# A change to a kernel

A Trainium2 kernel in raw Bass. Each change is traced through the code before it is run; then its result is given, and at the end why.

## The inputs

From the reference program:

~~~python
D_MODEL = 1024
BATCH = 1
SEQ = 2048
DEPTH = 1
MEM_LEN = 256
SB_HEADS = 4
SB_HEAD_DIM = 128
SB_WIDTH = SB_HEADS * SB_HEAD_DIM
Q_BLOCK = 128
POOL_WINDOWS = (2, 4, 8, 16)
POOL_GROUPS = 4
POOL_GROUP_DIM = 128
POOL_WIDTH = POOL_GROUPS * POOL_GROUP_DIM
LRU_BLOCKS = 8
LRU_BLOCK_DIM = 64
LRU_WIDTH = LRU_BLOCKS * LRU_BLOCK_DIM
CONV_WIDTH = 4
LRU_C = 8.0
XA_HEADS = 4
XA_HEAD_DIM = 128
XA_WIDTH = XA_HEADS * XA_HEAD_DIM
N_BRANCH = 4
BRANCH_WIDTH = 512
DN_ALPHA = (2 * DEPTH) ** 0.25
DN_BETA = (8 * DEPTH) ** -0.25
LN_EPS = 1e-5
SPLIT_SIZES = (SB_WIDTH, SB_WIDTH, SB_WIDTH, SB_WIDTH, POOL_WIDTH, POOL_WIDTH, LRU_WIDTH, LRU_WIDTH, XA_WIDTH, XA_WIDTH, N_BRANCH * D_MODEL)
IN_WIDTH = 10 * 512 + N_BRANCH * D_MODEL
kernel_name = 'hybrid_stickbreak_pool_rglru_memxattn'
_drawn_inputs = setup_inputs
def setup_inputs(seed: int = 0) -> dict:
    key = jax.random.key(seed)
    ks = jax.random.split(key, 20)
    f32 = jnp.float32
    nrm = lambda k, shape, fan_in, mult=1.0: jax.random.normal(k, shape, f32) * (fan_in ** -0.5) * mult
    x = jax.random.normal(ks[0], (BATCH, SEQ, D_MODEL), f32)
    mem = jax.random.normal(ks[1], (BATCH, MEM_LEN, D_MODEL), f32)
    w_in = nrm(ks[2], (DEPTH, D_MODEL, IN_WIDTH), D_MODEL)
    w_pool = nrm(ks[3], (DEPTH, POOL_GROUPS, POOL_GROUP_DIM, POOL_GROUP_DIM), POOL_GROUP_DIM)
    pool_scale = 1.0 + 0.02 * jax.random.normal(ks[4], (DEPTH, POOL_WIDTH), f32)
    conv_w = nrm(ks[5], (DEPTH, CONV_WIDTH, LRU_WIDTH), CONV_WIDTH)
    conv_b = 0.01 * jax.random.normal(ks[6], (DEPTH, LRU_WIDTH), f32)
    w_rg = nrm(ks[7], (DEPTH, LRU_BLOCKS, LRU_BLOCK_DIM, LRU_BLOCK_DIM), LRU_BLOCK_DIM)
    b_rg = 0.01 * jax.random.normal(ks[8], (DEPTH, LRU_WIDTH), f32)
    w_ig = nrm(ks[9], (DEPTH, LRU_BLOCKS, LRU_BLOCK_DIM, LRU_BLOCK_DIM), LRU_BLOCK_DIM)
    b_ig = 0.01 * jax.random.normal(ks[10], (DEPTH, LRU_WIDTH), f32)
    a_c = jax.random.uniform(ks[11], (DEPTH, LRU_WIDTH), f32, minval=0.9, maxval=0.999)
    sig = a_c ** (1.0 / LRU_C)
    lru_L = jnp.log(sig) - jnp.log1p(-sig)
    w_mem_kv = nrm(ks[12], (DEPTH, D_MODEL, 2 * XA_WIDTH), D_MODEL)
    w_branch = nrm(ks[13], (DEPTH, N_BRANCH, BRANCH_WIDTH, D_MODEL), BRANCH_WIDTH, DN_BETA)
    w_out = nrm(ks[14], (DEPTH, D_MODEL, D_MODEL), D_MODEL, DN_BETA)
    ln_g = 1.0 + 0.02 * jax.random.normal(ks[15], (DEPTH, D_MODEL), f32)
    ln_b = 0.02 * jax.random.normal(ks[16], (DEPTH, D_MODEL), f32)
    return {'x': x, 'mem': mem, 'w_in': w_in, 'w_pool': w_pool, 'pool_scale': pool_scale,
            'conv_w': conv_w, 'conv_b': conv_b, 'w_rg': w_rg, 'b_rg': b_rg, 'w_ig': w_ig, 'b_ig': b_ig,
            'lru_L': lru_L, 'w_mem_kv': w_mem_kv, 'w_branch': w_branch, 'w_out': w_out,
            'ln_g': ln_g, 'ln_b': ln_b}
def setup_inputs(seed=0):
    import zlib
    import numpy as np
    out = dict(_drawn_inputs(seed))
    spreads = {}
    factors = {'mem': 6.048,
     'pool_scale': 200.0,
     'conv_b': 200.0,
     'b_rg': 200.0,
     'b_ig': 200.0,
     'w_mem_kv': 5.701,
     'ln_g': 23.431,
     'ln_b': 23.421,
     'conv_w': 25.984,
     'w_rg': 64.0,
     'w_ig': 37.592,
     'lru_L': 44.536}
    for name, (base, spread) in spreads.items():
        noise = np.random.default_rng([zlib.crc32(name.encode()), seed]).standard_normal(out[name].shape)
        drawn = base * np.exp(spread * noise) if base else spread * noise
        out[name] = __import__('jax').numpy.asarray(drawn.astype(out[name].dtype))
    for name, factor in factors.items():
        out[name] = (out[name] * factor).astype(out[name].dtype)
    return out
~~~

## The kernel

This version passes the check below. Parts that the changes do not touch are left out, as marked.

~~~python
from contextlib import ExitStack
import concourse.bass as bass
from concourse import mybir
F32 = mybir.dt.float32
F32R = mybir.dt.float32r
ALU = mybir.AluOpType
ACT = mybir.ActivationFunctionType
AX_X = mybir.AxisListType.X
P = 128
SEQ = 2048
D = 1024
MEM = 256
HALVES = 2
T = SEQ // HALVES
C = 512
NC = T // C
KD = D // P
HEADS = 4
KB = HEADS
NB = 4
FT = D // P
# ... lines 22 to 55 left out
def wait_if(engine, semaphore, count):
    if count > 0:
        engine.wait_ge(semaphore, count)
# ... lines 59 to 75 left out
    g0 = half * PAIRS
# ... lines 77 to 88 left out
def build(nc, xt, xrow, memt, w8, w4, wgate, wpool, prm, cst, ln_g, ln_b, out):
    with ExitStack() as ctx:
        base = (nc.sbuf_base + 31) // 32 * 32
        KIB = 1024
        def at(name, kib, shape, dt=F32):
            return nc.alloc_sbuf_tensor_at(name, [P] + shape, dt, offset=base + int(kib * KIB))
        def sem(name):
            return ctx.enter_context(nc.semaphore(name))
        XBH = [at(f"XBH{b}", 8 * PLACE[b], [2, C], F32R) for b in range(NU)]
        XBL = [at(f"XBL{b}", 8 * PLACE[b] + 4, [2, C], F32R) for b in range(NU)]
# ... lines 99 to 103 left out
        R = 148
        RC = R + 71.25
# ... lines 106 to 116 left out
        PRM = at("PRM", RC + 2.25, [KB, P_ALL])
# ... lines 118 to 120 left out
        SM = at("SM", RC + 2.78125, [32])
# ... lines 122 to 138 left out
        GT = [ST[1], ST[2], ST[0], at("GT3", R + 28, [T])]
        YH = [at(f"YH{h}", R + k, [T], F32R) for h, k in enumerate((40, 44, 32, 36))]
        MB = [at(f"MB{i}", R + 60.25 + 4 * i, [T]) for i in range(2)]
        PS = [at(f"PS{i}", R + 32 + 4.0625 * i, [HALO + T]) for i in range(2)]
        PLH = at("PLH", R + 40.125, [T], F32R)
        PLL = at("PLL", R + 44.125, [T], F32R)
# ... lines 145 to 147 left out
        WPH = at("WPH", R + 2, [HEADS, P], F32R)
        WPL = at("WPL", R + 28, [HEADS, P], F32R)
        LI = [at(f"LI{i}", R + k, [T]) for i, k in enumerate((0, 32))]
        LR = [at(f"LR{i}", R + k, [T]) for i, k in enumerate((28, 52.03125))]
        XC = [at(f"XC{i}", R + 32 + 4 * i, [T]) for i in range(2)]
        XCH = at("XCH", R + 40, [T], F32R)
        XCL = at("XCL", R + 44, [T], F32R)
        LU = at("LU", R + 48, [4 + T])
        LG = [at(f"LG{i}", R + 52.03125 + 4 * i, [T]) for i in range(2)]
        LA, LT = at("LA", R + 60.03125, [T]), at("LT", R + 64.03125, [T])
        WGR = at("WGR", R + 68.25, [2, P])
        WGH = at("WGH", R + 69.25, [2, P], F32R)
# ... lines 160 to 171 stand in the diff
        ML = [at(f"ML{i}", 104 + 4 * i, [KD, P], F32R) for i in range(2)]
        LNG = at("LNG", R + 28, [D])
        LNB = at("LNB", R + 16, [D])
        RES = [at(f"RES{i}", R + k, [D]) for i, k in enumerate((20, 64.25, 24))]
        OR = [at(f"OR{i}", k, [KD, P]) for i, k in enumerate((112, 116, 120, 134, 124, 138, 128, 142))]
        XRAW = [at(f"XRAW{j}", R + 32 + 8 * j, [2, T]) for j in range(KD // 2)]
        CRAW = at("CRAW", 96, [C_ALL])
# ... lines 179 to 192 stand in the diff
        Z0, Z1, JX, ACC, OB = bank("Z0"), bank("Z1"), bank("JX"), bank("ACC"), bank("OB")
        ZB = [Z0, Z1, JX]
        BR = [[Z0, Z1], [ACC, OB]]
        KBANK = [ACC, OB, JX, J[2]]
        ROWS = J + [JX, Z0, Z1, ACC, OB]
        w_raw, w_hi, s_raw = [sem(f"w_raw{i}") for i in range(2)], sem("w_hi"), sem("s_raw")
        a_lo, s_lo, t_lo = sem("a_lo"), sem("s_lo"), sem("t_lo")
        pr_done, cp_done, ad_done = sem("pr_done"), sem("cp_done"), sem("ad_done")
        x_in, t_raw, x_hi, x_lo = [sem(f"x_in{i}") for i in range(KD // 2)], sem("t_raw"), sem("x_hi"), sem("x_lo")
        big_raw = [sem(f"big_raw{k}") for k in range(FT)]
        c_in, c_made, exp_l, small = sem("c_in"), sem("c_made"), sem("exp_l"), sem("small")
        m_in = [sem(f"m_in{i}") for i in range(2)]
        mk_hi, mk_kept = sem("mk_hi"), sem("mk_kept")
        mk_done, mk_free, mv_done, mv_free = sem("mk_done"), sem("mk_free"), sem("mv_done"), sem("mv_free")
        q_kept, k_kept, v_kept, y_kept = sem("q_kept"), sem("k_kept"), sem("v_kept"), sem("y_kept")
        k_hi, k_lo, q_in, q_hi, q_lo = sem("k_hi"), sem("k_lo"), sem("q_in"), sem("q_hi"), sem("q_lo")
        k_in, v_in = [sem(f"k_in{i}") for i in range(NK)], [sem(f"v_in{i}") for i in range(NV)]
        y_back = sem("y_back")
        v_tr, v_blk, never_made = sem("v_tr"), sem("v_blk"), sem("never_made")
        z_done, abs_done, exp_done, ln_done = sem("z_done"), sem("abs_done"), sem("exp_done"), sem("ln_done")
        p_done, p_masked, p_hi, p_lo = sem("p_done"), sem("p_masked"), sem("p_hi"), sem("p_lo")
        m_done, m_masked, acc_done = sem("m_done"), sem("m_masked"), sem("acc_done")
        arg_done, w_done, pv_done = sem("arg_done"), sem("w_done"), sem("pv_done")
        sig, sil, y_f, y_hi, y_lo = sem("sig"), sem("sil"), sem("y_f"), sem("y_hi"), sem("y_lo")
        b_raw, b_hi, b_lo = [sem(f"b_raw{i}") for i in range(2)], sem("b_hi"), sem("b_lo")
        branch_done, gate_sig, mu_done, merged = sem("branch_done"), sem("gate_sig"), sem("mu_done"), sem("merged")
        m_kept, mb_in, m_back = [sem(f"m_kept{i}") for i in range(2)], [sem(f"mb_in{i}") for i in range(2)], sem("m_back")
        pw_in, pw_hi, pw_lo = sem("pw_in"), sem("pw_hi"), sem("pw_lo")
        pl_f, pl_hi, pl_lo, mix_done = sem("pl_f"), sem("pl_hi"), sem("pl_lo"), sem("mix_done")
        gw_in, gw_hi, gw_lo = sem("gw_in"), sem("gw_hi"), sem("gw_lo")
        xc_act, xc_f, xc_lo = sem("xc_act"), sem("xc_f"), sem("xc_lo")
# ... lines 224 to 230 stand in the diff
        mt_hi, mt_lod, mt_lop = sem("mt_hi"), sem("mt_lod"), sem("mt_lop")
        row_done, row_free, stat_done = sem("row_done"), sem("row_free"), sem("stat_done")
        xr_in, ln_in, var_done, std_done = [sem(f"xr_in{i}") for i in range(3)], sem("ln_in"), sem("var_done"), sem("std_done")
        inv_done, scaled, o_ready, o_rest = sem("inv_done"), sem("scaled"), sem("o_ready"), sem("o_rest")
        o_out = [sem(f"o_out{i}") for i in range(3)]
# ... lines 236 to 239 left out
        def y_count(half, n, h=KB):
            return half * NB * KB * NC + (n * KB + h) * NC
        def f_count(half, n, f=FT):
            return (half * NB + n) * FT + f
        def add_count(half, n, f=FT):
            return (half * (NB - 1) + n - 1) * FT + f
        def wait_kept(engine, half, n, f):
            engine.wait_ge(m_kept[f % 2], 16 * (half * 14 + n * 4 + f // 2 + 1))
# ... lines 248 to 270 left out
        def _(sp):
# ... lines 272 to 327 left out
            def pair(g, after={}):
                for i in range(PIECES):
                    piece(g, i)
                    if i in after:
                        after[i]()
# ... lines 333 to 352 left out
            def load_merged(half, n, f):
                if f < 2:
                    wait_kept(sp, half, n - 1, f + 6)
                elif n == NB - 1 and f - 2 >= KEPT:
                    sp.wait_ge(merged, add_count(half, n, f - 1))
# ... lines 358 to 360 left out
            def keep_merged(half, n, f):
                if n:
                    sp.wait_ge(merged, add_count(half, n, f + 1))
# ... lines 364 to 379 left out
            def load_memory_keys(half, h):
                if h:
                    sp.wait_ge(sc_done, 4 * (half * HEADS + h))
                else:
                    sp.wait_ge(gates_done, 2 * HEADS * (half + 1))
                for i in range(2):
                    sp.dma_start(KM[i][:].bitcast(F32), km_keep[i, :, h * MEM:(h + 1) * MEM]).then_inc(km_back, 16)
            def load_memory_values(half, h):
                if h:
# ... lines 389 to 395 stand in the diff
                    if n == 2:
                        sp.wait_ge(y_f, y_count(half, 2))
                    elif n == 3:
                        sp.wait_ge(xo_done, NC * HEADS * (half + 1))
# ... lines 400 to 410 left out
                else:
                    def first_weights():
# ... lines 413 to 416 left out
                        else:
                            sp.wait_ge(sc_done, 4 * HEADS * (half + 1))
                        load_b(half, n, 0)
                    pair(g0, {8: first_weights})
                pair(g0 + 1, {7: first_sums, 9: lambda: load_b(half, n, 1)})
# ... lines 422 to 428 stand in the diff
                    exchange(half, n, 6)
# ... lines 430 to 463 left out
                load_x(0, j)
# ... lines 465 to 475 stand in the diff
                if r == HALVES * TB - 1:
                    sp.wait_ge(o_rest, 1)
# ... lines 478 to 490 stand in the diff
                        load_k(half, first_step(half, 0) + s)
# ... lines 492 to 494 left out
                merge(half, 0)
# ... lines 496 to 502 stand in the diff
                sp.wait_ge(branch_done, f_count(half, NB - 1))
# ... lines 504 to 509 left out
                sp.wait_ge(merged, add_count(half, NB - 1))
# ... lines 511 to 530 left out
        def _(pe):
            def pass3(to, w, x, first):
                (wh, wl), (xh, xl) = w, x
                nc.tensor.matmul(to, wh, xh, start=first, stop=True, skip_group_check=True)
                nc.tensor.matmul(to, wh, xl, start=False, stop=True, skip_group_check=True)
                return nc.tensor.matmul(to, wl, xh, start=False, stop=True, skip_group_check=True)
            def block_product(to, w, w0, b, first):
                for k in range(2):
                    mm = pass3(to[:], (w[0][:, w0 + k, :], w[1][:, w0 + k, :]), (XBH[b][:, k, :], XBL[b][:, k, :]),
# ... lines 540 to 542 left out
            def piece(g, i):
# ... lines 544 to 574 left out
                mm = block_product(to, w, w0 + i % 2 * 2, i, i in (0, 2, 4, 12))
# ... lines 576 to 579 left out
            def turn(g, part):
# ... lines 581 to 586 left out
                for j in range(4):
                    mm = nc.tensor.transpose(c[:, j * P:(j + 1) * P], v[:, (4 * part + j) * P:(4 * part + j + 1) * P],
                                             IDENT[:])
                mm.then_inc(v_tr, 1)
            def pair(g, inside={}):
                for i in range(PIECES):
                    if i in inside:
                        inside[i]()
                    piece(g, i)
            for h in range(HEADS):
                pe.wait_ge(big_raw[h], 16)
                for k in range(KD):
                    if h == 0 and k % (KD // 2) == 0:
                        pe.wait_ge(m_in[2 * k // KD], 16)
                    mm = nc.tensor.matmul(KBANK[h][:, 0:MEM], MW[:, h, k, :], MRAW[:, k, :], start=k == 0,
                                          stop=k == KD - 1)
                mm.then_inc(mk_done, 1)
            def memory_all_values():
                for k in range(HEADS, MEM_TILES):
                    pe.wait_ge(big_raw[k], 16)
                for m in range(MEM // P):
                    to = BR[0][m][:].rearrange("p (h d) -> p h d", h=HEADS)
                    for k in range(KD):
                        mm = nc.tensor.matmul(to, MRAW[:, k, m * P:(m + 1) * P], MW[:, HEADS:, k, :], start=k == 0,
# ... lines 611 to 668 left out
            def branch(half, n, i):
                for p in range(2):
# ... lines 671 to 675 left out
                    for k in range(KB):
                        for m, (w, y) in enumerate(((BH, YH), (BH, YL), (BL, YH))):
                            for c in range(NC):
                                mm = nc.tensor.matmul(BR[p][c][:], w[p][:, k, :], y[k][:, c * C:(c + 1) * C],
                                                      start=(k == 0 and m == 0), stop=(k == KB - 1 and m == 2))
                    mm.then_inc(branch_done, 1)
            def merge(half, n, inside={}):
                g0 = half * PAIRS + (M0, M1, M2, M3)[n]
                if n:
                    pair(g0, inside)
                for i in range(1, 4):
                    pair(g0 + i)
                    branch(half, n, i - 1)
                branch(half, n, 3)
            def mixing(half, h):
# ... lines 691 to 694 left out
                for c in range(NC):
                    s = slice(c * C, (c + 1) * C)
                    mm = pass3([Z0, Z1][c][:], (WPH[:, h, :], WPL[:, h, :]), (PLH[:, s], PLL[:, s]), True)
                mm.then_inc(mix_done, 1)
            def gates(half, h):
# ... lines 700 to 705 left out
                for r in range(2):
                    for c in range(NC):
                        s = slice(c * C, (c + 1) * C)
                        mm = pass3(BR[r][c][:], (WGH[:, r, :], WGL[:, r, :]), (XCH[:, s], XCL[:, s]), True)
                    mm.then_inc(gates_done, 1)
            def memory_scores(half, h):
# ... lines 712 to 716 left out
                wait_if(pe, pt_done, 4 * hh)
                for c in range(NC):
                    if c:
                        wait_if(pe, y_f, y_count(half, 3, h))
                    for t in range(C // P):
                        q = slice(c * C + t * P, c * C + (t + 1) * P)
                        to = BR[c][t // 2][:, (t % 2) * MEM:(t % 2 + 1) * MEM]
                        mm = pass3(to, (XQH[:, q], XQL[:, q]), (KM[0][:], KM[1][:]), True)
                        if t % 2:
                            mm.then_inc(sc_done, 1)
            def memory_turned(half, h):
                hh = half * HEADS + h
                for c in range(NC):
                    pe.wait_ge(nm_done, 4 * (NC * hh + c + 1))
                    for m in range(MEM // P):
                        for t in range(C // P):
                            mm = nc.tensor.transpose(BR[c][m][:, t * P:(t + 1) * P], PR[c][:, t, m * P:(m + 1) * P],
                                                     IDENT[:])
                        mm.then_inc(tr_done, 1)
# ... lines 736 to 746 stand in the diff
                pair(g0, {} if half else {4: memory_all_values})
                pair(g0 + 1)
                for h in range(HEADS):
                    attention(half, h)
                merge(half, 0)
                for h in range(HEADS):
                    pair(g0 + POOL0 + h, {8: lambda: mixing(half, h - 1)} if h else {})
                merge(half, 1, {8: lambda: mixing(half, HEADS - 1)})
                for h in range(HEADS):
                    pair(g0 + LRU0 + h, {5: lambda: gates(half, h - 1)} if h else {})
                merge(half, 2, {5: lambda: gates(half, HEADS - 1)})
                for h in range(HEADS):
                    pair(g0 + XA0 + h, {9: lambda: memory_turned(half, h - 1),
                                        12: lambda: memory_values(half, h - 1)} if h else {})
                    memory_scores(half, h)
                merge(half, 3, {9: lambda: memory_turned(half, HEADS - 1), 12: lambda: memory_values(half, HEADS - 1)})
                def part_of(t, part, ks):
                    to = ROWS[(2 * t + part) % 8]
                    for k in ks:
                        mm = pass3(to[:], (MH[t % 2][:, k, :], ML[t % 2][:, k, :]), (WO[part][0][:, k, :],
# ... lines 767 to 798 left out
        def _(act):
# ... lines 800 to 814 left out
            def second_tile(g):
                act.wait_ge(w_raw[1], 16 * (g + 1))
                wait_if(act, pr_done, PRODUCTS * g)
                nc.scalar.copy(WH2[:], RAW[1][:, 4:8, :]).then_inc(w_hi, 1)
            def gates_read(half, n, f):
                if n:
                    act.wait_ge(merged, add_count(half, n, f) + 1)
                else:
                    act.wait_ge(mu_done, f_count(half, n, f) + 1)
            def room(g, p):
# ... lines 825 to 836 left out
                elif kind == "merge" and i >= 2:
                    gates_read(half, n, 2 * i + p - 4)
                elif kind == "merge" and n == 0:
# ... lines 840 to 843 left out
                        act.wait_ge(sil, half * NB * KB + HEADS)
                    elif p:
# ... lines 846 to 851 stand in the diff
                        act.wait_ge(y_f, y_count(half, 2, HEADS - 1))
                elif kind == "pool":
# ... lines 854 to 868 left out
                elif p == 0:
                    act.wait_ge(sc_done, 4 * (half * HEADS + i))
                elif i > 1:
                    act.wait_ge(sil, (half * NB + 3) * KB + i - 1)
            def shared(g, p, c, bank, made):
                act.wait_ge(pr_done, PRODUCTS * g + made)
                nc.scalar.copy(dest(g)[p][:, c * C:(c + 1) * C], J[(g + bank) % 2][:]).then_inc(cp_done, 1)
# ... lines 876 to 906 left out
            def pair(g, after={}):
                for i in range(PIECES):
                    piece(g, i)
                    if i in after:
                        after[i]()
# ... lines 912 to 946 left out
            for dst, col, n in ((IDENT, C_ID, P), (SUFFIX, C_SUF, P), (CARRY, C_CAR, P), (DIAG, C_DIAG, P)):
                nc.scalar.copy(dst[:], CRAW[:, col:col + n]).then_inc(c_made, 1)
            nc.scalar.copy(COUNT[:].rearrange("p a b -> p (a b)"), CRAW[:, C_CNT:C_ALL]).then_inc(c_made, 1)
# ... lines 950 to 973 left out
            def load_queries(half, h):
                act.wait_ge(q_kept, 16 * (half * HEADS + h + 1))
# ... lines 976 to 982 stand in the diff
            def split_queries(half, h):
# ... lines 984 to 1036 left out
            def merge(half, n, after={}):
                g0 = half * PAIRS + (M0, M1, M2, M3)[n]
                if n:
                    pair(g0, after)
                if n % 2 == 0:
                    table(SET_EXP_TANH)
                gate(g0, 0)
                if n == 2:
                    hooks = {3: lambda: (gate(g0, 1), split_y(half, n, (2, 3))),
                             7: lambda: (split_b(half, n, 0), split_b(half, n, 1))}
                else:
                    split_b(half, n, 0)
                    split_b(half, n, 1)
                    hooks = {3: lambda: (gate(g0, 1), split_y(half, n))}
                hooks[11] = lambda: gate(g0 + 1, 0)
                pair(g0 + 1, hooks)
                for i in range(2, 4):
                    gate(g0 + i - 1, 1)
                    split_b(half, n, 2 * i - 2)
                    split_b(half, n, 2 * i - 1)
                    pair(g0 + i, {11: lambda: gate(g0 + i, 0)})
                gate(g0 + 3, 1)
                if n == NB - 1:
                    for k in range(4):
                        split_out(half, k)
                split_b(half, n, 6)
                if n == NB - 1:
                    for k in range(4, 7):
                        split_out(half, k)
                split_b(half, n, 7)
                if n == NB - 1:
                    split_out(half, 7)
# ... lines 1069 to 1133 left out
            def memory_queries(half, h):
                act.wait_ge(ad_done, 4 * (half * PAIRS + XA0 + h) + 2)
                wait_if(act, sc_done, 4 * (half * HEADS + h))
                nc.scalar.mul(XQH[:], XQR[:], SCALE).then_inc(xq_hi, 1)
            def memory_weights(half, h):
                hh = half * HEADS + h
                wait_if(act, tr_done, 4 * hh)
                for c in range(NC):
                    act.wait_ge(mx_done, 2 * (NC * hh + c) + 2)
                    for t in range(C // P):
                        k = 16 * c + t
# ... lines 1145 to 1150 stand in the diff
                g0 = half * PAIRS
                if half:
# ... lines 1153 to 1155 left out
                              3: lambda: [unit_hi(half, u) for u in (12, 13)]})
                else:
# ... lines 1158 to 1165 stand in the diff
                        nc.scalar.activation(SM[:, KB:2 * KB], SM[:, 0:KB], ACT.Exp, scale=-1.0).then_inc(exp_l, 1)
                    pair(g0, {1: lambda: [unit_hi(half, u) for u in (10, 11, 6, 7)],
# ... lines 1168 to 1173 left out
                merge(half, 0)
# ... lines 1175 to 1177 left out
                merge(half, 1, {1: lambda: (pooled(half, HEADS - 1), pool_silu(half, HEADS - 1))})
                for h in range(HEADS):
                    hooks = {8: lambda: split_gate_weights(half, h), 9: lambda: first_tap(half, h),
                             11: lambda: convolved(half, h)}
                    if h:
                        hooks[5] = lambda: gate_values(half, h - 1)
                        hooks[11] = lambda: (decays(half, h - 1), convolved(half, h), root(half, h - 1))
                    pair(g0 + LRU0 + h, hooks)
                merge(half, 2, {5: lambda: gate_values(half, HEADS - 1), 9: lambda: decays(half, HEADS - 1),
                                12: lambda: (split_y(half, 2, (0, 1)), root(half, HEADS - 1))})
                for h in range(HEADS):
                    hooks = {9: lambda: memory_queries(half, h)}
# ... lines 1190 to 1197 stand in the diff
                    if t == 1:
                        act.wait_ge(wo_dve, half * 6 + 5)
                    if t >= 2:
                        act.wait_ge(row_done, 2 * (half * TB + t - 1))
                    nc.scalar.copy(MH[t % 2][:, ks, :], MERGED[:, ks, t * P:(t + 1) * P]).then_inc(mt_hi, 1)
# ... lines 1203 to 1236 left out
        def _(dve):
            chain = [0]
            def link(ins):
                chain[0] += 1
                ins.then_inc(small, 1)
                dve.wait_ge(small, chain[0])
            V_ = nc.vector
            def unit_lo(half, u):
                raw, hi, lo = unit(u)
                dve.wait_ge(x_hi, NU * half + HI_ORDER[half].index(u) + 1)
                if u not in PLAIN:
                    dve.wait_ge(t_raw, 8 * half + SUM_ORDER[half].index(u - T2 + T4 if u in (T2, T2 + 1) else u) + 1)
                    if u in (T3, T3 + 1):
                        dve.wait_ge(t_raw, 8 * half + SUM_ORDER[half].index(u - T3 + T2) + 1)
                V_.tensor_tensor(lo, raw, hi.bitcast(F32), ALU.subtract).then_inc(x_lo, 1)
# ... lines 1252 to 1322 left out
            def pair(g, after={}):
                for i in range(PIECES):
                    piece(g, i)
                    if i in after:
                        after[i]()
# ... lines 1328 to 1439 left out
            def gated(half, n, f):
# ... lines 1441 to 1444 left out
                for c in range(NC):
                    s = slice(c * C, (c + 1) * C)
                    to = GT[f % 4][:, s] if n else MB[f % 2][:, s]
                    mm = V_.scalar_tensor_tensor(to, GT[f % 4][:, s], 1.0, BR[f % 2][c][:], ALU.add, ALU.mult)
# ... lines 1449 to 1461 left out
            def merge(half, n, after={}):
                g0 = half * PAIRS + (M0, M1, M2, M3)[n]
                if n:
                    pair(g0, after)
                hooks = {5: lambda: rest_y(half, n)}
                if n == 2:
                    hooks = {1: lambda: recur(half, HEADS - 1), 5: lambda: rest_y(half, n, (2, 3))}
                pair(g0 + 1, hooks)
                for i in range(2, 4):
                    for f in (2 * i - 4, 2 * i - 3):
                        gated(half, n, f)
                        add(half, n, f)
                    pair(g0 + i)
                if n < NB - 1:
                    for f in range(4, 8):
                        gated(half, n, f)
                        add(half, n, f)
                    return
                rest_out(half, 0)
                rest_out(half, 2)
                gated(half, n, 4)
                rest_out(half, 4)
                gated(half, n, 5)
                rest_out(half, 5)
                rest_out(half, 6)
                gated(half, n, 6)
                add(half, n, 6)
                rest_rows(half, 0, slice(0, 6), 1)
                rest_out(half, 7)
                gated(half, n, 7)
                add(half, n, 7)
# ... lines 1493 to 1527 left out
            def convolve(half, h):
                xc = XC[h % 2]
                dve.wait_ge(xc_act, 4 * (half * HEADS + h) + 3)
                for j in range(1, TAPS):
                    mm = V_.scalar_tensor_tensor(xc[:], LU[:, 1 + j:1 + j + T], PRM[:, h, j:j + 1], xc[:], ALU.mult,
# ... lines 1533 to 1541 left out
            def convolved(half, h):
                dve.wait_ge(xc_act, 4 * (half * HEADS + h) + 4)
                V_.tensor_tensor(XCL[:], XC[h % 2][:], XCH[:].bitcast(F32), ALU.subtract).then_inc(xc_lo, 1)
            def recur(half, h):
# ... lines 1546 to 1550 left out
                link(V_.scalar_tensor_tensor(r, LI[h // 3][:], 1.0, r, ALU.add, ALU.mult))
                link(V_.scalar_tensor_tensor(r, r, 0.5 * ROOT_DOWN, XC[h % 2][:], ALU.mult, ALU.mult))
                link(V_.tensor_copy(SM2[:, 0:1], HSTATE[:, h:h + 1]))
                link(V_.tensor_tensor_scan(LT[:], LA[:], r, SM2[:, 0:1], ALU.mult, ALU.add))
                link(V_.tensor_copy(HSTATE[:, h:h + 1], LT[:, T - 1:T]))
                dve.wait_ge(sil, (half * NB + 2) * KB + h + 1)
                for c in range(NC):
                    s = slice(c * C, (c + 1) * C)
                    V_.tensor_tensor(Y[h][:, s], LT[:, s], Y[h][:, s], ALU.mult).then_inc(y_f, 1)
            def memory_max(half, h):
                hh = half * HEADS + h
                wait_if(dve, ex_done, 4 * NC * hh)
                for c in range(NC):
                    m = 16 * c + 4
                    for i in range(2):
                        dve.wait_ge(sc_done, 2 * (NC * hh + c) + i + 1)
                        V_.reduce_max(SM[:, m + 2 * i:m + 2 * i + 2], BR[c][i][:].rearrange("p (t m) -> p t m", t=2),
                                      AX_X, negate=True).then_inc(mx_done, 1)
            def memory_norm(half, h):
                hh = half * HEADS + h
# ... lines 1571 to 1578 stand in the diff
            def memory_queries(half, h):
                dve.wait_ge(xq_hi, half * HEADS + h + 1)
                V_.scalar_tensor_tensor(XQL[:], XQR[:], SCALE, XQH[:].bitcast(F32), ALU.mult, ALU.subtract
                                        ).then_inc(xq_lo, 1)
            def memory_turned(half, h):
                hh = half * HEADS + h
# ... lines 1585 to 1594 stand in the diff
                    dve.wait_ge(xo_done, NC * hh + c + 1)
                    dve.wait_ge(sil, (half * NB + 3) * KB + h + 1)
                    y = Y[h][:, c * C:(c + 1) * C]
                    V_.tensor_tensor(y, BR[1][c][:], y, ALU.mult).then_inc(y_f, 1)
            def rest_rows(half, t, ks, count):
# ... lines 1600 to 1602 left out
                V_.tensor_tensor(ML[t][:, ks, :], MERGED[:, ks, t * P:(t + 1) * P], MH[t][:, ks, :].bitcast(F32),
                                 ALU.subtract).then_inc(mt_lod, 1)
# ... lines 1605 to 1621 left out
            def normed(half, t):
# ... lines 1623 to 1625 left out
                V_.reciprocal(ln[:, L_INV:L_INV + 1], ln[:, L_STD:L_STD + 1]).then_inc(inv_done, 1)
# ... lines 1627 to 1629 left out
            for half in range(HALVES):
                g0 = half * PAIRS
                if half:
                    for u in SUM_ORDER[half][4:]:
                        x_sum(half, u)
                    unit_lo(half, 6)
                    unit_lo(half, 7)
                    pair(g0, {1: lambda: [unit_lo(half, u) for u in (8, 9)],
                              5: lambda: [unit_lo(half, u) for u in (10, 11, 12, 13)]})
# ... lines 1639 to 1642 left out
                    pair(g0 + 1, {1: lambda: last_rows(TB - 2), 6: lambda: last_rows(TB - 1)})
                else:
# ... lines 1645 to 1654 stand in the diff
                    attention(half, h)
                output(half, HEADS - 1, 1)
                if half == 0:
                    decay_rates()
                merge(half, 0)
                for h in range(HEADS):
                    hooks = {9: lambda: windows(half, h, (0, 1)), 11: lambda: windows(half, h, (2, 3)),
                             13: lambda: differences(half, h)}
                    if h:
                        hooks[4] = lambda: silu(half, 1, h - 1, PG[(h - 1) % 2][:])
                        hooks[8] = lambda: mixed(half, h - 1)
                    pair(g0 + POOL0 + h, hooks)
                merge(half, 1, {4: lambda: silu(half, 1, HEADS - 1, PG[(HEADS - 1) % 2][:]),
                                8: lambda: mixed(half, HEADS - 1)})
                for h in range(HEADS):
                    hooks = {9: lambda: convolve(half, h), 13: lambda: convolved(half, h)}
                    if h:
                        hooks[11] = lambda: (silu(half, 2, h - 1, LG[(h - 1) % 2][:]), variance(half, h - 1))
# ... lines 1673 to 1683 left out
                for h in range(HEADS):
                    hooks = hooks_of(h - 1) if h else {}
# ... lines 1686 to 1713 left out
        def _(pool):
# ... lines 1715 to 1751 left out
            def pair(g, after={}):
                for i in range(PIECES):
                    piece(g, i)
                    if i in after:
                        after[i]()
# ... lines 1757 to 1788 left out
            def merge(half, n, after={}):
                g0 = half * PAIRS + (M0, M1, M2, M3)[n]
                if n:
                    pair(g0, after)
                if n == 2:
                    pair(g0 + 1, {11: lambda: (rest_b(half, n, 0), rest_b(half, n, 1))})
                else:
                    rest_b(half, n, 0)
                    rest_b(half, n, 1)
                    pair(g0 + 1)
                for i in range(2, 4):
                    rest_b(half, n, 2 * i - 2)
                    rest_b(half, n, 2 * i - 1)
                    pair(g0 + i)
                if n == NB - 1:
                    rest_out(half, 1)
                rest_b(half, n, 6)
                if n == NB - 1:
                    add(half, 4)
                rest_b(half, n, 7)
                if n == NB - 1:
                    rest_out(half, 3)
                    add(half, 5)
# ... lines 1812 to 1910 left out
~~~

## The check

Each version is built for the chip and then run in the instruction-level simulator with its race detector on. The run must end, and the outputs must be finite and agree with the reference within bounds. A version can fail by a data race, a semaphore race, a deadlock, NaN or inf, wrong values, a read of memory that it has not written, or a refusal by the build. The simulator fills memory that was never written with NaN and refuses most reads of bytes that still belong to an earlier tile.

## Change 1, to the kernel above

~~~diff
--- before.py
+++ after.py
@@ -160,12 +160,13 @@
         WGL = at("WGL", R + 70.25, [2, P], F32R)
         XQH = at("XQH", R + 32, [T], F32R)
         PR = [at(f"PR{c}", R + 36 + 4 * c, [C // P, MEM]) for c in range(NC)]
-        PT = [at(f"PT{c}", R + k, [MEM // P, C]) for c, k in enumerate((44, 60.25))]
+        PTH = [at(f"PTH{c}", R + k, [MEM // P, C], F32R) for c, k in enumerate((44, 60.25))]
+        PTL = [at(f"PTL{c}", R + k, [MEM // P, C], F32R) for c, k in enumerate((0, 64.25))]
         XQL = at("XQL", R + 48, [T], F32R)
         XQR = at("XQR", R + 48, [T])
         AG = [at(f"AG{i}", R + 52 + 4 * i, [T]) for i in range(2)]
         KM = [at(f"KM{i}", R + 68.25 + i, [MEM], F32R) for i in range(2)]
-        VM = at("VM", R + 70.25, [MEM // P, P])
+        VM = [at(f"VM{i}", R + k, [MEM // P, P], F32R) for i, k in enumerate((70.25, 28))]
         WO = [[at(f"WO{i}H", 32 * i, [KD, C], F32R), at(f"WO{i}L", 32 * i + 16, [KD, C], F32R)] for i in range(2)]
         MERGED = at("MERGED", 64, [FT, T])
         MH = [at(f"MH{i}", 96 + 4 * i, [KD, P], F32R) for i in range(2)]
@@ -179,14 +180,14 @@
         MW = at("MW", 32, [MEM_TILES, KD, P])
         MRAW = at("MRAW", 104, [KD, MEM])
         KMA = [at(f"KMA{i}", R + 24 + 4 * i, [HEADS, MEM], F32R) for i in range(2)]
-        VMA = at("VMA", R + 64.25, [HEADS, MEM // P, P])
+        VMA = [at(f"VMA{i}", R + k, [HEADS, MEM // P, P], F32R) for i, k in enumerate((16, 64.25))]
         pk_q = nc.dram_tensor("pk_q", (HALVES, HEADS, P, T), F32).ap()
         pk_k = nc.dram_tensor("pk_k", (HEADS, P, SEQ // P, 2, P), F32).ap()
         pk_v = nc.dram_tensor("pk_v", (HEADS, P, SEQ), F32).ap()
         pk_y = nc.dram_tensor("pk_y", (2, P, T), F32).ap()
         pk_m = nc.dram_tensor("pk_m", (FT, P, T), F32).ap()
         km_keep = nc.dram_tensor("km_keep", (2, P, HEADS * MEM), F32).ap()
-        vm_keep = nc.dram_tensor("vm_keep", (P, HEADS * MEM), F32).ap()
+        vm_keep = nc.dram_tensor("vm_keep", (2, P, HEADS * MEM), F32).ap()
         def bank(name):
             return ctx.enter_context(nc.psum_tensor(name, [P, C], F32))
         J = [bank(f"J{i}") for i in range(3)]
@@ -224,7 +225,7 @@
         gates_done, l_sig, l_act = sem("gates_done"), sem("l_sig"), sem("l_act")
         l_var, l_root = sem("l_var"), sem("l_root")
         km_back, vm_back, xq_hi, xq_lo = sem("km_back"), sem("vm_back"), sem("xq_hi"), sem("xq_lo")
-        sc_done, xm_step, mx_done, ex_done = sem("sc_done"), sem("xm_step"), sem("mx_done"), sem("ex_done")
+        sc_done, pt_hi, mx_done, ex_done = sem("sc_done"), sem("pt_hi"), sem("mx_done"), sem("ex_done")
         nm_done, tr_done, pt_done, xo_done = sem("nm_done"), sem("tr_done"), sem("pt_done"), sem("xo_done")
         wo_hi = sem("wo_hi")
         wo_dve, wo_pool = sem("wo_dve"), sem("wo_pool")
@@ -389,7 +390,10 @@
                     sp.wait_ge(xo_done, NC * (half * HEADS + h))
                 else:
                     sp.wait_ge(gates_done, 2 * HEADS * (half + 1))
-                sp.dma_start(VM[:].rearrange("p m d -> p (m d)"), vm_keep[:, h * MEM:(h + 1) * MEM]).then_inc(vm_back, 16)
+                    sp.wait_ge(merged, add_count(half, 2))
+                for i in range(2):
+                    sp.dma_start(VM[i][:].rearrange("p m d -> p (m d)").bitcast(F32),
+                                 vm_keep[i, :, h * MEM:(h + 1) * MEM]).then_inc(vm_back, 16)
             def merge(half, n):
                 g0 = half * PAIRS + (M0, M1, M2, M3)[n]
                 def first_sums():
@@ -422,7 +426,6 @@
                 pair(g0 + 2, {4: lambda: exchange(half, n, 0), 9: lambda: load_b(half, n, 2)})
                 if n == 2:
                     load_memory_keys(half, 0)
-                    load_memory_values(half, 0)
                 if n < NB - 1:
                     pair(g0 + 3, {4: lambda: exchange(half, n, 2), 9: lambda: load_b(half, n, 3)})
                     exchange(half, n, 4)
@@ -465,11 +468,13 @@
             sp.dma_start(CRAW[:], cst).then_inc(c_in, 16)
             sp.dma_start(PRM[:], prm).then_inc(c_in, 16)
             load_w(1, 0)
-            sp.wait_ge(mk_free, HEADS)
-            sp.wait_ge(mv_free, MEM // P)
-            for i in range(2):
-                sp.dma_start(km_keep[i], KMA[i][:].rearrange("p h m -> p (h m)").bitcast(F32)).then_inc(mk_kept, 16)
-            sp.dma_start(vm_keep, VMA[:].rearrange("p h m d -> p (h m d)")).then_inc(mk_kept, 16)
+            def keep_memory():
+                sp.wait_ge(mk_free, HEADS)
+                for i in range(2):
+                    sp.dma_start(km_keep[i], KMA[i][:].rearrange("p h m -> p (h m)").bitcast(F32)).then_inc(mk_kept, 16)
+                sp.wait_ge(mv_free, MEM // P)
+                for i in range(2):
+                    sp.dma_start(vm_keep[i], VMA[i][:].rearrange("p h m d -> p (h m d)").bitcast(F32)).then_inc(mk_kept, 16)
             def store_rows(half, t):
                 r = half * TB + t
                 sp.wait_ge(o_ready, r + 1)
@@ -478,13 +483,13 @@
                 sp.dma_start(out[r * P:(r + 1) * P, :], RES[t % 3][:]).then_inc(o_out[t % 3], 16)
             for half in range(HALVES):
                 g0 = half * PAIRS
-                pair(g0)
+                pair(g0, {} if half else {13: keep_memory})
                 def last_rows():
                     if half:
                         for t in (TB - 2, TB - 1):
                             store_rows(half - 1, t)
                 def first_keys():
-                    sp.wait_ge(mk_kept, 48)
+                    sp.wait_ge(mk_kept, 64)
                     sp.wait_ge(x_lo, NU * (half + 1))
                     wait_if(sp, o_out[1], 16 * 3 * half)
                     for s in range(NK):
@@ -496,7 +501,9 @@
                 for n, first in enumerate((POOL0, LRU0, XA0)):
                     for h in range(HEADS):
                         hooks = {5: lambda: load_gate_weights(half, h)} if n == 1 else {}
-                        if n == 2 and h:
+                        if n == 2 and not h:
+                            hooks = {5: lambda: load_memory_values(half, h)}
+                        elif n == 2:
                             hooks = {0: lambda: load_memory_keys(half, h), 13: lambda: load_memory_values(half, h)}
                         pair(g0 + first + h, hooks)
                     merge(half, n + 1)
@@ -736,11 +743,10 @@
             def memory_values(half, h):
                 hh = half * HEADS + h
                 pe.wait_ge(pt_done, 4 * (hh + 1))
-                pe.wait_ge(vm_back, 16 * (hh + 1))
+                pe.wait_ge(vm_back, 32 * (hh + 1))
                 for c in range(NC):
                     for m in range(MEM // P):
-                        mm = nc.tensor.matmul(BR[1][c][:], VM[:, m, :], PT[c][:, m, :], start=m == 0,
-                                              stop=m == MEM // P - 1)
+                        mm = pass3(BR[1][c][:], (VM[0][:, m, :], VM[1][:, m, :]), (PTH[c][:, m, :], PTL[c][:, m, :]), m == 0)
                     mm.then_inc(xo_done, 1)
             for half in range(HALVES):
                 g0 = half * PAIRS
@@ -846,6 +852,8 @@
                         act.wait_ge(m_done, S_END[half])
                 elif kind == "merge":
                     gates_read(half, n - 1, 2 * i + p + 4)
+                    if n == 3 and i:
+                        act.wait_ge(xo_done, NC * HEADS * (half + 1))
                     if n == 1 and i:
                         act.wait_ge(mix_done, HEADS * (half + 1))
                     if n == 2 and i:
@@ -976,7 +984,7 @@
                 wait_if(act, z_done, first_step(half, h))
                 if h == 0:
                     act.wait_ge(x_lo, NU * (half + 1))
-                    act.wait_ge(mk_kept, 48)
+                    act.wait_ge(mk_kept, 64)
                     wait_if(act, o_out[0], 16 * 3 * half)
                     wait_if(act, o_out[2], 16 * 2 * half)
                 act.dma_start(QR[:], pk_q[half, h]).then_inc(q_in, 16)
@@ -1145,6 +1153,15 @@
                         nc.scalar.activation(PR[c][:, t, :], BR[c][t // 2][:, (t % 2) * MEM:(t % 2 + 1) * MEM],
                                              ACT.Exp, bias=SM[:, k + 4:k + 5],
                                              accum_out=SM[:, k + 8:k + 9]).then_inc(ex_done, 1)
+            def memory_turned(half, h):
+                hh = half * HEADS + h
+                wait_if(act, xo_done, NC * hh)
+                for c in range(NC):
+                    for m in range(MEM // P):
+                        act.wait_ge(tr_done, 2 * (NC * hh + c) + m + 1)
+                        if h == 0 and c:
+                            wait_kept(act, half, 2, 6)
+                        nc.scalar.copy(PTH[c][:, m, :], BR[c][m][:]).then_inc(pt_hi, 1)
             def memory_silu(half, h):
                 silu_of(half, 3, h, half * PAIRS + XA0 + h, AG[h % 2][:])
             for half in range(HALVES):
@@ -1158,8 +1175,8 @@
                     def values_out():
                         for m in range(MEM // P):
                             act.wait_ge(mv_done, m + 1)
-                            nc.scalar.copy(VMA[:, :, m, :], BR[0][m][:].rearrange("p (h d) -> p h d", h=HEADS)
-                                           ).then_inc(mv_free, 1)
+                            nc.scalar.copy(VMA[0][:, :, m, :], BR[0][m][:].rearrange("p (h d) -> p h d", h=HEADS)
+                                           ).then_inc(mk_hi, 1)
                     def exponential_of_rates():
                         act.wait_ge(small, 2)
                         table(SET_EXP_TANH)
@@ -1190,8 +1207,10 @@
                     if h:
                         hooks[1] = lambda: memory_weights(half, h - 1)
                         hooks[5] = lambda: memory_silu(half, h - 1)
+                        hooks[8] = lambda: memory_turned(half, h - 1)
                     pair(g0 + XA0 + h, hooks)
-                merge(half, 3, {1: lambda: memory_weights(half, HEADS - 1), 5: lambda: memory_silu(half, HEADS - 1)})
+                merge(half, 3, {1: lambda: memory_weights(half, HEADS - 1), 5: lambda: memory_silu(half, HEADS - 1),
+                                8: lambda: memory_turned(half, HEADS - 1)})
                 def split_rows(t, ks):
                     act.wait_ge(merged, add_count(half, NB - 1, ks.stop))
                     act.wait_ge(m_back, 16 * KEPT * (half + 1))
@@ -1571,8 +1590,7 @@
                 for c in range(NC):
                     m = 16 * c
                     dve.wait_ge(ex_done, 4 * (NC * hh + c + 1))
-                    V_.reciprocal(SM[:, m + 12:m + 16], SM[:, m + 8:m + 12]).then_inc(xm_step, 1)
-                    dve.wait_ge(xm_step, NC * hh + c + 1)
+                    link(V_.reciprocal(SM[:, m + 12:m + 16], SM[:, m + 8:m + 12]))
                     for t in range(C // P):
                         V_.tensor_scalar(PR[c][:, t, :], PR[c][:, t, :], SM[:, m + 12 + t:m + 13 + t], None,
                                          ALU.mult).then_inc(nm_done, 1)
@@ -1585,10 +1603,11 @@
                 wait_if(dve, xo_done, NC * hh)
                 for c in range(NC):
                     for m in range(MEM // P):
-                        dve.wait_ge(tr_done, 2 * (NC * hh + c) + m + 1)
+                        dve.wait_ge(pt_hi, 2 * (NC * hh + c) + m + 1)
                         if h == 0 and c:
-                            wait_kept(dve, half, 2, 6)
-                        V_.tensor_copy(PT[c][:, m, :], BR[c][m][:]).then_inc(pt_done, 1)
+                            wait_kept(dve, half, 2, 7)
+                        V_.tensor_tensor(PTL[c][:, m, :], BR[c][m][:], PTH[c][:, m, :].bitcast(F32), ALU.subtract
+                                         ).then_inc(pt_done, 1)
             def memory_output(half, h):
                 hh = half * HEADS + h
                 for c in range(NC):
@@ -1645,10 +1664,15 @@
                     unit_lo(0, 6)
                     x_sum(0, T4 + 1)
                     unit_lo(0, 7)
+                    def memory_values_rest():
+                        for m in range(MEM // P):
+                            dve.wait_ge(mk_hi, HEADS + m + 1)
+                            V_.tensor_tensor(VMA[1][:, :, m, :], BR[0][m][:].rearrange("p (h d) -> p h d", h=HEADS),
+                                             VMA[0][:, :, m, :].bitcast(F32), ALU.subtract).then_inc(mv_free, 1)
                     pair(g0, {1: lambda: [unit_lo(0, u) for u in (8, 9)],
-                              5: lambda: [unit_lo(0, u) for u in (10, 11, 12, 13)]})
+                              5: lambda: [unit_lo(0, u) for u in (10, 11, 12, 13)], 9: memory_values_rest})
                     pair(g0 + 1)
-                dve.wait_ge(mk_kept, 48)
+                dve.wait_ge(mk_kept, 64)
                 for h in range(HEADS):
                     if h == 0:
                         V_.tensor_scalar(NEVER[:], DIAG[:], -1.0, 1e30, ALU.add, ALU.mult).then_inc(never_made, 1)
~~~

### Trace

1. Hunks in order.
- Addresses: `PT` becomes `PTH` (R+44, R+60.25) and `PTL` (R+0, R+64.25). `VM` gains a second part at R+28.
- `VMA` becomes two parts (R+16, R+64.25) and `vm_keep` gains a leading 2.
- Semaphores: `xm_step` goes, `pt_hi` comes.
- SP: the value load becomes two DMAs with an added `merged` wait. The first head's load moves from merge 2 to piece 5 of pair XA0. `keep_memory` moves to piece 13 of the first pair, and `mk_kept` goes 48 to 64.
- PE: `memory_values` uses `pass3`, and `vm_back` counts 32 per head.
- ACT: `room` gains an `xo_done` wait. New `memory_turned` at hook 8. `values_out` increments `mk_hi`.
- DVE: `link` in `memory_norm`, a subtraction into `PTL`, and `memory_values_rest` at hook 9.

2. Bytes and shapes. `[MEM // P, C]` is 2·512·4 = 4 KiB, so PTL0 is R+0..4, PTL1 R+64.25..68.25 (all of MB[1]), and PTH1 R+60.25..64.25 (all of MB[0]). VM[1] is R+28..29. Each VMA is 4·2·128·4 = 4 KiB. All lie inside the old range, so space does not grow.

3. Who owned PTH1 and PTL1 before? MB of merge 2. ACT has `wait_kept(act, half, 2, 6)`: m_kept[0] ≥ 16·(14·half+12). DVE has `wait_kept(dve, half, 2, 7)`: m_kept[1] at the same count. Both precede the first write at h=0, c=1. SP issues those stores in merge 2's exchanges, before XA0, so neither wait blocks on later SP work. The next owner is MB in merge 3, whose printed load path has `sp.wait_ge(xo_done, NC*HEADS*(half+1))`. Every PT read is over by then.

4. Who owned R+0..4? Among others, LI[0], WPH and, it seems, GT[2] = ST[0]; ST's address is left out. The existing rule `act.wait_ge(y_f, y_count(half, 2, HEADS - 1))` for heads 0 to 2 fits GT[2] lying on LI[0] (`LI[h//3]`). GT[2]'s last merge 2 readers are `gated` and `add` on DVE. PTL0's first write follows on DVE, and its `pt_hi` wait rests on tr_done, nm_done and earlier DVE work. Afterwards merge 3 writes GT[2] and GT[3] at i=1, where `room` has the new `if n == 3 and i: act.wait_ge(xo_done, ...)` at 8·(half+1). GT[0] and GT[1] are other ST tiles.

5. VM[1] against GT[3] and LR[0]. Does the first load overwrite a gate still being read? SP waits `merged` ≥ add_count(half,2): for half 0, 1·8+8 = 16, the last add of merge 2. LR[0] is consumed by recur earlier, which those DVE adds follow. For h≥1 SP waits `xo_done` NC·hh, so PE has finished the previous values. Merge 3's GT[3] and later LNG come after the same `xo_done` wait or later. The load at XA0 piece 5 waits on DVE adds preceding DVE's own XA0 pair; those need exchanges SP has already issued. No cycle shows.

6. vm_back counts. Head 0: 2 DMAs, 32; PE waits 32·1. Head 3 of half 1: hh=7, wait 256 = 8·32. Full totals are awaited, so partial increments of two transfers cannot stand in for each other. The DMA page of the Trainium skill says only the full increment means landed data, which holds here.

7. The turned handshake by hand. hh=0: PE increments tr_done to 1..4. ACT waits 2·(2·0+c)+m+1 = 1,2,3,4 and copies, pt_hi 1..4. DVE waits the same pt_hi values and gives pt_done 1..4. PE waits pt_done ≥ 4. At hh=7, ACT waits 29..32 and PE 32. PE then overwrites BR[1][0..1] after both ACT and DVE have read them. Can ACT and DVE meet in a bank? DVE reads bank (c,m) only after ACT's copy of it completed, while ACT is on another bank. The next scores wait pt_done 4·hh. No collision arises.

8. Reuse across heads: ACT and DVE both have `wait_if(..., xo_done, NC*hh)` before rewriting PTH and PTL. PTH0 at R+44 was YH[1] in merge 2, read by PE branches. The transposes come later on PE, and the Trainium skill's TensorE page says matmuls complete in program order, so tr_done covers those reads.

9. Deadlock over ACT hook 8? ACT waits tr_done from PE's hook before piece 9. PE then needs pieces up to 8 and nm_done. ACT has done its piece 8 and the exponentials at hook 1. Piece bodies and DVE's hooks are partly left out; the printed order forms no cycle. The `room` wait at merge 3 i=1 follows ACT's last memory_turned in pair(g0), while PE's last memory_values is at piece 12 of that pair.

10. The start. ACT's key splits bring `mk_hi` to HEADS, as the new wait presumes (the key lines are left out). values_out then gives 5 and 6, and DVE waits `HEADS + m + 1` = 5, 6. mv_free reaches 2. SP's keep_memory waits mk_free 4 and mv_free 2, then does four DMAs: 64. The three printed waits are 64. Hook 13 is an index other pairs also use.

11. Does VMA[0] at R+16 meet a destination of the first two pairs? LNB occupies R+16 and is used in `last_rows` while half 1 runs pair(g0+1), so those destinations must already avoid it. Attention's loads on SP and ACT and its DVE work wait mk_kept 64. SP's weight loads in pair 0 now run ahead of mv_free; they go to RAW, whose address is left out, and load_w(1, 0) already preceded the wait.

12. Operands. DVE's subtractions take one PSUM and one SBUF input. fp32r tiles are written by ACT or DVE, or moved with `.bitcast(F32)` on equal dtypes, so nothing casts on HWDGE. `pass3` starts at m == 0 only, so V·P sums hi·hi, hi·lo and lo·hi over both m. vm_keep's columns h·256 match `(h m d)`.

13. `link` in memory_norm increments `small` and waits its own count. ACT's `small` ≥ 2 is met earlier and only DVE increments. The reciprocal still completes before its use as a scalar.

14. Weighing. No printed line yields a fault. The riskiest new access is PTL0 and VM[1] on the gate tiles of merges 2 and 3; the `merged` wait on SP and the `xo_done` wait in `room` close it. The left-out room calls, ST address and start hooks leave some risk. The forecast is a pass.

Verdict before the run: it passes the check (chance of passing: 79 in 100).

### Result

The version passed the check. It also gave the right result on a Trainium2 chip.

## Why change 1 passed

A near version read memory that it had not written, or went out of bounds:

~~~text
RuntimeError: Attempt to read data for sbuf tensor XRAW3_234 (id: 191) accessed memory that's potentially conflicting with
  - VMA0_240 (line 94, 
~~~

From that version to this one:

~~~diff
--- before.py
+++ after.py
@@ -181,5 +181,5 @@
         MRAW = at("MRAW", 104, [KD, MEM])
         KMA = [at(f"KMA{i}", R + 24 + 4 * i, [HEADS, MEM], F32R) for i in range(2)]
-        VMA = [at(f"VMA{i}", R + k, [HEADS, MEM // P, P], F32R) for i, k in enumerate((60.25, 64.25))]
+        VMA = [at(f"VMA{i}", R + k, [HEADS, MEM // P, P], F32R) for i, k in enumerate((16, 64.25))]
         pk_q = nc.dram_tensor("pk_q", (HALVES, HEADS, P, T), F32).ap()
         pk_k = nc.dram_tensor("pk_k", (HEADS, P, SEQ // P, 2, P), F32).ap()
~~~

The change doubles `VMA`, so a second 4 KiB tile must live beside the raw input while the first pair still splits it. That is where it could most easily break. `XRAW[j]` lies at `R + 32 + 8 * j` and holds 8 KiB, so the four end at R+64, and `XRAW3` is R+56 to R+64. The kernel before had one `VMA` at R+64.25, past that end.

The near version put part 0 at R+60.25, so 3.75 KiB of it lay on `XRAW3`. ACT writes it in `values_out`. A later read of `XRAW3` was refused, with `VMA0` named as the conflict. The reader is not named; likely it is a splitting step such as `unit_lo`, which takes `raw` and runs in hooks of the same first pair.

The line `enumerate((16, 64.25))` keeps it right: part 0 becomes R+16 to R+20, below `XRAW` and below `KMA`, which starts at R+24. Part 1 keeps the proven place.

The rule comes from the message: the simulator refuses most reads of a tile's bytes while they still belong to another tile that has taken them. What the near version does on a chip was not run. The second parts of `PT` and `VM` hold by the `wait_kept`, `merged` and `xo_done` waits.

The trace in hindsight. The forecast was right, but the trace did not reach the place where the near version broke. Step 11 tested `VMA[0]` at R+16 against the destinations of the first two pairs and against `LNB`, never against `XRAW`, which spans R+32 to R+64. Steps 3 to 8 decided its pass, and their counts recompute: 16·(14·half+12), 16, 256, 29 to 32. One detail of step 10 is out of order: `keep_memory` issues the two key stores before it waits for `mv_free`, not after; its total of 64 stands. 

Left-out lines carried step 4 (the address of `ST`), step 9 (piece bodies), step 10 (the key splits that raise `mk_hi`) and step 11 (`RAW` and pair destinations). The pass settles those doubts for the simulator, and the chip run gave the right result.

To carry over. When a change adds a second part to a tile filled early in a kernel with hand-placed addresses, compare its byte range with every tile still being read then, the raw inputs included, as well as with its later owners.
